# A change to a kernel

A Trainium2 kernel in raw Bass. Each change is traced through the code before it is run; then its result is given, and at the end why.

## The inputs

From the reference program:

~~~python
D_MODEL = 1024
BATCH = 1
SEQ = 256
DEPTH = 2
HEAD_DIM = 64
ROPE_THETA = 10000.0
EPS = 1e-6
SWA_WIDTH = D_MODEL // 2
SWA_Q_HEADS = SWA_WIDTH // HEAD_DIM
SWA_KV_HEADS = SWA_Q_HEADS // 4
SWA_GROUP = SWA_Q_HEADS // SWA_KV_HEADS
WINDOW = 128
BLOCK = 128
DIFF_V_DIM = 2 * HEAD_DIM
DIFF_WIDTH = D_MODEL - SWA_WIDTH
DIFF_HEADS = DIFF_WIDTH // DIFF_V_DIM
MIX_WIDTH = SWA_WIDTH + DIFF_WIDTH
COL_QA = SWA_Q_HEADS * HEAD_DIM
COL_KA = SWA_KV_HEADS * HEAD_DIM
COL_VA = SWA_KV_HEADS * HEAD_DIM
COL_QD = DIFF_HEADS * 2 * HEAD_DIM
COL_KD = DIFF_HEADS * 2 * HEAD_DIM
COL_VD = DIFF_HEADS * DIFF_V_DIM
IN_COLS = COL_QA + COL_KA + COL_VA + COL_QD + COL_KD + COL_VD
SPLITS = [COL_QA, COL_QA + COL_KA, COL_QA + COL_KA + COL_VA,
          COL_QA + COL_KA + COL_VA + COL_QD,
          COL_QA + COL_KA + COL_VA + COL_QD + COL_KD]
D_FF = 3584
N_EXPERTS = 8
TOP_K = 2
MOE_ROWS = 256
N_DENSE = (DEPTH + 1) // 2
N_MOE = DEPTH // 2
N_MOD = 6
def setup_inputs(seed: int = 0) -> dict:
    key = jax.random.key(seed)
    ks = jax.random.split(key, 24)
    f32 = jnp.float32
    nrm = lambda k, shape, s: jax.random.normal(k, shape, f32) * s
    D, F, E = D_MODEL, D_FF, N_EXPERTS
    return {
        "x": nrm(ks[0], (BATCH, SEQ, D), 1.0),
        "c": nrm(ks[1], (BATCH, D), 1.0),
        "positions": jnp.broadcast_to(jnp.arange(SEQ, dtype=jnp.int32)[None, :], (BATCH, SEQ)),
        "ada_w": nrm(ks[2], (DEPTH, D, N_MOD * D), D ** -0.5),
        "ada_b": nrm(ks[3], (DEPTH, N_MOD * D), 0.02),
        "norm_mix_g": 1.0 + nrm(ks[4], (DEPTH, D), 0.02),
        "norm_ffn_g": 1.0 + nrm(ks[5], (DEPTH, D), 0.02),
        "w_in": nrm(ks[6], (DEPTH, D, IN_COLS), D ** -0.5),
        "w_out": nrm(ks[7], (DEPTH, MIX_WIDTH, D), MIX_WIDTH ** -0.5),
        "sink": nrm(ks[8], (DEPTH, SWA_Q_HEADS), 0.5),
        "lam_q1": nrm(ks[9], (DEPTH, HEAD_DIM), 0.1),
        "lam_k1": nrm(ks[10], (DEPTH, HEAD_DIM), 0.1),
        "lam_q2": nrm(ks[11], (DEPTH, HEAD_DIM), 0.1),
        "lam_k2": nrm(ks[12], (DEPTH, HEAD_DIM), 0.1),
        "subln_g": 1.0 + nrm(ks[13], (DEPTH, DIFF_V_DIM), 0.02),
        "ffn_w_gate": nrm(ks[14], (N_DENSE, D, F), D ** -0.5),
        "ffn_w_up": nrm(ks[15], (N_DENSE, D, F), D ** -0.5),
        "ffn_w_down": nrm(ks[16], (N_DENSE, F, D), F ** -0.5),
        "router_w": nrm(ks[17], (N_MOE, D, E), D ** -0.5),
        "moe_w_gate": nrm(ks[18], (N_MOE, E, D, F), D ** -0.5),
        "moe_w_up": nrm(ks[19], (N_MOE, E, D, F), D ** -0.5),
        "moe_w_down": nrm(ks[20], (N_MOE, E, F, D), F ** -0.5),
        "final_g": 1.0 + nrm(ks[21], (D,), 0.02),
    }
def setup_inputs(seed=0):
    import zlib
    import numpy as np
    out = dict(_drawn_inputs(seed))
    spreads = {}
    factors = {'norm_mix_g': 2.72,
     'sink': 64.0,
     'lam_q1': 4.274,
     'lam_q2': 2.974,
     'subln_g': 3.343,
     'final_g': 7.581}
    for name, (base, spread) in spreads.items():
        noise = np.random.default_rng([zlib.crc32(name.encode()), seed]).standard_normal(out[name].shape)
        drawn = base * np.exp(spread * noise) if base else spread * noise
        out[name] = __import__('jax').numpy.asarray(drawn.astype(out[name].dtype))
    for name, factor in factors.items():
        out[name] = (out[name] * factor).astype(out[name].dtype)
    return out
~~~

## The kernel

This version passes the check below. Parts that the changes do not touch are left out, as marked.

~~~python
import math
from contextlib import ExitStack
import numpy as np
import concourse.bass as bass
from concourse import mybir
ALU = mybir.AluOpType
ACT = mybir.ActivationFunctionType
AX_X = mybir.AxisListType.X
F32 = mybir.dt.float32
F32R = mybir.dt.float32r
I32 = mybir.dt.int32
U32 = mybir.dt.uint32
P = 128
D = 1024
SEQ = 256
DEPTH = 2
NT = SEQ // P
KD = D // P
HEAD = 64
# ... lines 20 to 25 left out
D_FF = 3584
BLOCK = 512
NB = D_FF // BLOCK
# ... lines 29 to 36 left out
CH = 4096
PART = CH // 2
PARTS = 6
IN_CHUNKS = 5
OUT_CHUNKS = 2
# ... lines 42 to 51 stand in the diff
FF_BASE = [b + OUT_PARTS for b in OUT_BASE]
UNITS = 16
PAIRS = UNITS // 2
IN_ORDER = [(0, 0), (1, 0), (0, 1), (1, 1)] + [(c, t) for c in range(2, IN_CHUNKS) for t in range(NT)]
OUT_ORDER = [(0, 0), (1, 0), (0, 1), (1, 1)]
OUT_BANK = {(0, 0): 2, (1, 0): 4, (0, 1): 3, (1, 1): 5}
TURNS = 2 * NT
# ... lines 59 to 72 left out
RAW_OF = [(p + (p > 6) + (p > 13)) % RAWS for p in range(CHUNKS)]
# ... lines 74 to 89 left out
HIGH_OF = [p % 3 for p in range(CHUNKS)]
# ... lines 91 to 96 left out
        self.sem, self.n = sem, 0
# ... lines 98 to 101 left out
def plan_ring():
    loads, holder, plan = [0] * RING, [None] * RING, {}
    def put(name, slot, holds):
        plan[name] = (slot, holder[slot], loads[slot] + 16)
        loads[slot] += 16
        holder[slot] = holds
    def mixer(layer, at):
        for c in range(IN_CHUNKS):
            put(("in", layer, c), (at + c) % RING, ("split", IN_BASE[layer] + 2 * c + 2))
# ... lines 111 to 117 stand in the diff
    plan["dense"] = list(loads)
# ... lines 119 to 126 stand in the diff
def build(nc, x_in, c_in, positions, inv_freq, ada_w, ada_b, mix_g, ffn_g, w_in, w_out, sink,
          lam_q1, lam_k1, lam_q2, lam_k2, subln_g, w_gate, w_up, w_down,
          router_w, moe_gate, moe_up, moe_down, final_g, out):
    plan = plan_ring()
    with ExitStack() as ctx:
# ... lines 132 to 136 left out
        def place(name, shape, dtype, at=None):
            words = int(np.prod(shape[1:]))
            size = words * 4
            return nc.alloc_sbuf_tensor_at(name, shape, dtype, offset=region(size) if at is None else at)
        at_raw = region(RING * CH * 4)
        W = place("weights", [P, RING, CH], F32, at_raw)
        Hg = place("weights_hi", [P, 2, CH], F32R)
        Lg = place("weights_lo", [P, 2, CH], F32R)
        at = region(2 * CH * 4)
# ... lines 146 to 154 left out
        xn = place("xn", [P, NT, D], F32)
        hTh = place("hT_hi", [P, KD, SEQ], F32R)
        at_low = region(KD * SEQ * 4)
        hTl = place("hT_lo", [P, KD, SEQ], F32R, at_low)
        xsT = place("xsT", [P, KD, SEQ], F32, at_low)
        at = region(3 * 512 * 4)
        modrow = place("modrow", [P, 3, 512], F32, at)
# ... lines 162 to 167 stand in the diff
        v = place("v", [P, NT, 640], F32, at)
        rope_a = place("rope_a", [P, 512], F32, at + 5120)
        rope_b = place("rope_b", [P, 512], F32, at + 5120 + 2048)
# ... lines 171 to 185 left out
        m_act = place("m_act", [P, D], F32, at + 4 * HU * 4)
        maTh = place("m_actT_hi", [P, 8, P], F32R, at + 8 * HU * 4)
# ... lines 188 to 193 stand in the diff
        before = place("before", [P, P], F32)
        at_mask = region(NT * SEQ * 4)
        mask = place("mask", [P, NT, SEQ], F32, at_mask)
        vcols = place("vcols", [P, 40], F32)
        c_rep = place("c_rep", [P, KD, 32], F32)
# ... lines 199 to 263 left out
        y_rows = nc.dram_tensor("y_rows_of_slots", (N_SLOT, P, D), F32, kind="Internal").ap()
# ... lines 265 to 267 left out
        ps = ctx.enter_context(nc.psum_tensor("ps", [P, 8, 512], F32))
        def sem(name):
            return ctx.enter_context(nc.semaphore(name))
# ... lines 271 to 276 stand in the diff
        hi_done, lo_done, parts_used = sem("hi_done"), sem("lo_done"), sem("parts_used")
        ada_used, mod_ready, cols_ps, cols_ready = sem("ada_used"), sem("mod_ready"), sem("cols_ps"), sem("cols_ready")
        gate_mix, gate_ff = sem("gate_mix"), sem("gate_ff")
        sq_done, ms_done, rstd_done, xn_done = sem("sq_done"), sem("ms_done"), sem("rstd_done"), sem("xn_done")
        tr_ps, tr_copied, tr_hi, tr_lo = sem("tr_ps"), sem("tr_copied"), sem("tr_hi"), sem("tr_lo")
# ... lines 282 to 288 left out
        at_ps, at_hi, at_lo = sem("at_ps"), sem("at_hi"), sem("at_lo")
        x_ffn, tile_ps = sem("x_ffn"), sem("tile_ps")
# ... lines 291 to 352 left out
        def copied(n, i):
            return TURNS * (2 * (n // 3) + (1 if n % 3 else 0)) + i + 1
        def score_rows(par):
            return ps[:, 4 + 2 * par:6 + 2 * par, :].rearrange("p h (e n) -> p (h e) n", e=2)
# ... lines 357 to 362 stand in the diff
            i = c + (IN_CHUNKS if kind == "out" else 0)
            hslot = 2 if (kind, c) == ("out", 1) else i % 2
            for h in range(2):
                if hslot == 2:
                    freed = 0
                elif i >= 2:
# ... lines 369 to 378 left out
        def _(sp):
            def free(holder):
                if holder is None:
                    return
                what, value = holder
                if what == "ada":
                    sp.wait_ge(ada_used, value)
                else:
                    sp.wait_ge(hi_done, value)
                    sp.wait_ge(lo_done, value)
            def load(name, dst, src):
                slot, holder, _ = plan[name]
                free(holder)
                sp.dma_start(dst, src).then_inc(w_loaded[slot], 16)
            def ada(chunks):
                for layer, n in chunks:
                    slot = plan[("ada", layer, n)][0]
                    load(("ada", layer, n), W[:, slot, :].rearrange("p (k n) -> p k n", k=2),
                         ada_v[layer, n // 4, n % 4])
            def columns_in(layer):
                for c in range(IN_CHUNKS):
                    n = 512 if c < IN_CHUNKS - 1 else 256
                    slot = plan[("in", layer, c)][0]
                    load(("in", layer, c), W[:, slot, 0:KD * n].rearrange("p (k n) -> p k n", k=KD),
                         in_v[layer, :, :, 512 * c:512 * c + n])
            def columns_out(layer, c):
                slot = plan[("out", layer, c)][0]
                load(("out", layer, c), W[:, slot, :].rearrange("p (k n) -> p k n", k=KD),
                     out_v[layer, :, :, 512 * c:512 * c + 512])
            def mixer(layer):
                columns_in(layer)
                columns_out(layer, 0)
                ada(ADA_LATER[layer])
# ... lines 412 to 433 stand in the diff
                dst = gu_view(raw[RAW_OF[p]], n)
                for g, view in enumerate((moe_gate_v, moe_up_v)):
                    src = view[bass.ds(e, 1), :, k:k + per, 1024 * n:1024 * n + WIDE[n]]
                    sp.dma_start(dst[:, :, g, :], src.rearrange("a p k n -> p (a k) n")).then_inc(
                        m_loaded[RAW_OF[p]], 16)
            def load_down(e, t, r):
                dst = raw[r][:].rearrange("p (j n) -> p j n", n=D)
                for h in range(2):
                    src = moe_down_v[bass.ds(e, 1), t, :, 2 * h:2 * h + 2, :]
                    sp.dma_start(dst[:, 2 * h:2 * h + 2, :], src.rearrange("a p j n -> p (a j) n")).then_inc(
                        m_loaded[r], 16)
            def store_y(s):
# ... lines 446 to 456 stand in the diff
                    sp.wait_ge(parts_used, IN_BASE[1] + IN_PARTS)
            def slot(s, e, before, first=False):
                def room(p):
                    value = taken_earlier(s, p, RAW_OF)
                    if value is None:
                        first_free(RAW_OF[p])
                    else:
                        sp.wait_ge(m_used, value)
                for n in range(NPH):
# ... lines 466 to 468 left out
                    if n == 2:
# ... lines 470 to 472 left out
                        sp.dma_start(xs_rows[:], x_rows[bass.ds(s + 1, 1)].rearrange("a p n -> p (a n)")).then_inc(
# ... lines 474 to 489 left out
            for dst, src in row_loads:
                sp.dma_start(dst, src).then_inc(rows_loaded, 16)
            ada([(0, n) for n in range(ADA_FIRST)])
# ... lines 493 to 499 stand in the diff
                slot(s + 1, s + 1, s)
            sp.wait_ge(table_ready, 1)
            with sp.Fori(0, MAX_OVER) as o:
                used = sp.value_load(table[0:1, 1, bass.ds(o, 1)], min_val=0, max_val=1)
                with sp.If(used > 0):
                    prior = sp.value_load(table[0:1, 0, bass.ds(o, 1)], min_val=0, max_val=N_EXP - 1)
                    e = sp.value_load(table[0:1, 0, bass.ds(o + 1, 1)], min_val=0, max_val=N_EXP - 1)
# ... lines 507 to 510 left out
            for i in range(2 * NT):
                t, cols = tiles_of(2 * DEPTH)[i // 2], slice(512 * (i % 2), 512 * (i % 2) + 512)
                sp.wait_ge(out_ready, i + 1)
                sp.dma_start(out[0, t * P:t * P + P, cols], xn[:, t, cols]).then_inc(out_written, 16)
            sp.wait_ge(out_written, 16 * 2 * NT)
        @block.gpsimd
        def _(pool):
            pool.memset(ident[:], 0.0).then_inc(setup_done, 1)
            pool.memset(mask[:], 0.0).then_inc(setup_done, 1)
            pool.memset(ones[:], 1.0).then_inc(setup_done, 1)
# ... lines 521 to 535 left out
            for dst, src in const_loads:
                pool.dma_start(dst, src).then_inc(consts_loaded, 16)
            def norm(n):
                for i, t in enumerate(tiles_of(n)):
                    pool.wait_ge(ms_done, NT * n + i + 1)
                    pool.tensor_tensor(rstd[:, t:t + 1], ms[:, t:t + 1], half_neg[:, 0:1], ALU.pow).then_inc(
# ... lines 542 to 548 stand in the diff
                        pool.dma_start(gate[32 * j:32 * j + 32, which, 512 * h:512 * h + 512],
                                       modrow[32 * g:32 * g + 32, r, :]).then_inc(done, 16)
            for layer in range(DEPTH):
# ... lines 552 to 562 left out
            for t in range(NT):
                for r in range(2):
                    i = 2 * t + r
                    pool.indirect_dma_start(
                        out=x_rows_flat, out_offset=bass.IndirectOffsetOnAxis(dest[:, i:i + 1].bitcast(U32), 0),
                        in_=xn[:, t, :], in_offset=None).then_inc(rows_put, 16)
            pool.wait_ge(y_early, 16)
            for t in range(NT):
                for r in range(2):
                    i = 2 * t + r
                    pool.indirect_dma_start(
                        out=yg[:, r, t, :], out_offset=None, in_=y_rows_flat,
                        in_offset=bass.IndirectOffsetOnAxis(dest[:, i:i + 1].bitcast(U32), 0)).then_inc(y_got, 16)
            norm(4)
        @block.scalar
        def _(act):
            for t in range(NT):
                act.dma_start(x[:, t, :], x_in[0, t * P:t * P + P, :]).then_inc(x_loaded, 16)
            for dst, src in bias_loads(0, slice(0, 1)):
                act.dma_start(dst, src).then_inc(bias_loaded, 16)
            for dst, src in step_loads:
                act.dma_start(dst, src, allow_slow_non_contiguous=True).then_inc(steps_loaded, 16)
            act.wait_ge(rows_loaded, 16 * len(row_loads))
            act.activation(vecrows[0:KD, :], vecrows[0:KD, :], ACT.Silu).then_inc(vec_silu, 1)
            def high(q, wslot, hslot, off, n, loaded, freed):
                act.wait_ge(w_loaded[wslot], loaded)
                if not isinstance(freed, int) or freed > 0:
                    act.wait_ge(parts_used, freed)
                act.activation(halves(hslot)[0][:, off:off + n], W[:, wslot, off:off + n],
                               ACT.Copy).then_inc(hi_done, 1)
# ... lines 593 to 595 left out
            def square(n, i):
# ... lines 597 to 599 left out
                act.activation(xn[:, t, :], x[:, t, :], ACT.Square, accum_out=ssq[:, t:t + 1]).then_inc(sq_done, 1)
# ... lines 601 to 606 left out
            def turned_high(n, i):
                if n % 3 == 1:
                    act.wait_ge(tr_ps, TURNS * n + i + 1)
# ... lines 610 to 655 left out
            def dense():
                base, nu = FF_BASE[0], 4
                part = lambda b, i: high_part(base, plan["dense"], b, i)
                def silu(b, i):
                    if i < nu - 1:
                        act.wait_ge(gu_ps, b * (nu - 1) + (i + 1))
                    else:
                        act.wait_ge(parts_used, b * PARTS + (base + 4))
                    act.activation(sg[:, i % 2, :], ps[:, 4 + i % 2, 0:HB], ACT.Silu).then_inc(silu_done, 1)
                def turned(b, i, one_bank):
                    act.wait_ge(at_ps, b * nu + (i + 1))
                    act.activation(aTh[:, i % 2, :, :], turn_bank(i, one_bank).rearrange("p (k n) -> p k n", k=2),
                                   ACT.Copy).then_inc(at_hi, 1)
                def first():
# ... lines 670 to 672 left out
                    turned(0, 0, False)
# ... lines 674 to 676 left out
                    turned(0, 1, False)
                    silu(0, 2)
                    after(0)
                def after(b):
                    part(b + 1, 0)
# ... lines 682 to 689 stand in the diff
                    part(b, 5)
                    silu(b, 0)
                    for i in range(1, nu - 1):
                        turned(b, i - 1, one_bank)
                        silu(b, i)
                def last():
                    b = NB - 1
# ... lines 697 to 701 left out
                    turned(b, nu - 1, True)
# ... lines 703 to 705 left out
                first()
                act.dma_start(x_rows.rearrange("s p n -> p s n"),
# ... lines 708 to 716 stand in the diff
                value = taken_earlier(s, p, HIGH_OF)
                if value is None:
                    act.wait_ge(parts_used, OUT_BASE[1] + (4 if p else 2))
                else:
                    act.wait_ge(m_used, value)
# ... lines 722 to 735 left out
            def first_input():
                for half in range(2):
                    act.wait_ge(gather_ps, half + 1)
# ... lines 739 to 748 left out
                    act.activation(hTh[:, ks, 0:P], xsT[:, ks, P:], ACT.Copy).then_inc(slot_hi if half else first_hi, 1)
# ... lines 750 to 752 left out
            def slot(s, first=False):
# ... lines 754 to 811 left out
            for dst, src in bias_loads(0, slice(1, 3)):
                act.dma_start(dst, src).then_inc(bias_loaded, 16)
# ... lines 814 to 820 left out
            for dst, src in bias_loads(1, slice(0, 1)):
                act.dma_start(dst, src).then_inc(bias_loaded, 16)
# ... lines 823 to 835 left out
            for dst, src in bias_loads(1, slice(1, 3)):
                act.dma_start(dst, src).then_inc(bias_loaded, 16)
# ... lines 838 to 879 left out
        def _(dve):
# ... lines 881 to 883 left out
            def low(q, wslot, hslot, off, n):
                at = slice(off, off + n)
                hi, lo = halves(hslot)
                dve.wait_ge(hi_done, q + 1)
                dve.tensor_tensor(lo[:, at], W[:, wslot, at], hi[:, at].bitcast(F32),
                                  ALU.subtract).then_inc(lo_done, 1)
# ... lines 890 to 915 left out
            def differences():
# ... lines 917 to 923 left out
                for layer in range(DEPTH):
                    start = 0.8 - 0.6 * math.exp(-0.3 * layer)
                    dve.tensor_scalar(neglam[:, layer:layer + 1], neglam[:, layer:layer + 1], -start, None, ALU.add)
# ... lines 927 to 930 left out
            def columns():
                dve.wait_ge(vec_ps, 1)
# ... lines 933 to 942 stand in the diff
                    i = dve.tensor_copy(modc[:, layer, 2 * r:2 * r + 2, :].rearrange("p a (b i) -> p (a b) i", i=4),
                                        ps[:, bank, :].rearrange("p (i g x) -> p g i x", g=4, x=32)[:, :, :, 0])
                then(i)
                for layer, (a, b) in NEW_KINDS[n]:
                    f = 0 if a == 0 else 1
                    g = KD * (1 + 2 * f + layer)
# ... lines 949 to 952 left out
            def mean_square(n, i):
                t = tiles_of(n)[i]
                dve.wait_ge(sq_done, NT * n + i + 1)
                dve.tensor_scalar(ms[:, t:t + 1], ssq[:, t:t + 1], 1.0 / D, EPS, ALU.mult, ALU.add).then_inc(ms_done, 1)
            def normal(n, i):
                t = tiles_of(n)[i]
                dve.wait_ge(rstd_done, NT * n + i + 1)
                if n < 4:
                    dve.tensor_scalar(xn[:, t, :], x[:, t, :], rstd[:, t:t + 1], None, ALU.mult).then_inc(xn_done, 1)
# ... lines 962 to 966 left out
            def turned_copy(n, i):
                layer, f, q = n // 3, 1 if n % 3 else 0, i % 2
                dve.wait_ge(tr_ps, TURNS * n + i + 1)
                if i >= 2:
                    dve.wait_ge(tr_hi, TURNS * n + i - 1)
                    dve.wait_ge(tr_lo, TURNS * n + i - 1)
# ... lines 973 to 977 left out
            def turned_low(n, i):
                dve.wait_ge(tr_hi, TURNS * n + i + 1)
                src = turned_rows(n, i) if n % 3 == 1 else tmp_part(i)
                dve.tensor_tensor(token_part(hTl, i), src, token_part(hTh, i).bitcast(F32),
                                  ALU.subtract).then_inc(tr_lo, 1)
            def rope(layer, c, t):
# ... lines 984 to 991 left out
                bank = ps[:, j % 4, :]
# ... lines 993 to 1018 left out
            def maxima(layer, j):
                u, par, q, m, t = PAIRS * layer + j, j % 2, j % 4, pair(2 * j), j // 4
                dve.wait_ge(s_ps, u + 1)
                rows = score_rows(par)
# ... lines 1023 to 1026 left out
                if m < 4:
# ... lines 1028 to 1030 left out
                    dve.tensor_tensor(by_unit(sinkm[:, q, :]), here[1], by_unit(negm[:, q, :]),
                                      ALU.add).then_inc(max_done, 1)
# ... lines 1033 to 1051 left out
            def head_out(layer, j):
                u, q, m, t = PAIRS * layer + j, j % 4, pair(2 * j), j // 4
                dve.wait_ge(o_ps, 2 * u + 2)
                dst, src = xn[:, t, m * P:m * P + 2 * P], ps[:, j % 2, 0:2 * P]
# ... lines 1056 to 1063 left out
            def attention(layer):
# ... lines 1065 to 1068 left out
                for j in range(PAIRS + 3):
# ... lines 1070 to 1078 left out
                    if j in (5, 9):
# ... lines 1080 to 1082 left out
                        dve.tensor_scalar(ms_d[:, four], ssq_d[:, four], 1.0 / P, EPS, ALU.mult,
                                          ALU.add).then_inc(dms_done, 1)
# ... lines 1085 to 1096 left out
            def mixed(layer, n):
# ... lines 1098 to 1100 left out
                else:
                    dve.wait_ge(parts_used, OUT_BASE[layer] + 2 * c + 2)
                cols = slice(512 * c, 512 * c + 512)
                then(dve.tensor_tensor(tmp_row[:, n % 2, :], ps[:, OUT_BANK[(c, t)], :], gate[:, 0, cols], ALU.mult))
                dve.tensor_tensor(x[:, t, cols], x[:, t, cols], tmp_row[:, n % 2, :], ALU.add).then_inc(x_mixed, 1)
            def low_part(base, b, i):
                low(b * PARTS + (base + i), i // 2, i // 2, (i % 2) * PART, PART)
            def dense():
                base, nu = FF_BASE[0], 4
                part = lambda b, i: low_part(base, b, i)
                def gated(b, i):
                    dve.wait_ge(silu_done, b * nu + (i + 1))
                    dve.tensor_tensor(act_sb[:, i % 2, :], sg[:, i % 2, :], ps[:, 4 + i % 2, HB:2 * HB],
                                      ALU.mult).then_inc(act_done, 1)
                def turned(b, i, one_bank):
                    dve.wait_ge(at_hi, b * nu + (i + 1))
                    dve.tensor_tensor(aTl[:, i % 2, :, :], turn_bank(i, one_bank).rearrange("p (k n) -> p k n", k=2),
                                      aTh[:, i % 2, :, :].bitcast(F32), ALU.subtract).then_inc(at_lo, 1)
                def first():
# ... lines 1120 to 1122 left out
                    turned(0, 0, False)
# ... lines 1124 to 1126 left out
                    gated(0, 1)
                    part(0, 5)
                    turned(0, 1, False)
                    gated(0, 2)
                    after(0)
                def after(b):
# ... lines 1133 to 1154 stand in the diff
                    gated(b, nu - 1)
                    mod_columns(2)
                    turned_copy(3, 0)
                    turned(b, nu - 1, True)
                    turned_copy(3, 1)
                    turned_low(3, 0)
                    low_of("in", 1, 0, 0)
# ... lines 1162 to 1170 stand in the diff
                dve.wait_ge(m_hi, taken(s, p))
                dve.tensor_tensor(raw_lo[r][:], raw[r][:], raw_hi[h][:].bitcast(F32), ALU.subtract).then_inc(m_lo, 1)
            def act_turned(f, wide):
# ... lines 1174 to 1182 left out
            def slot(s, first=False):
                def gated(n):
                    u = WIDE[n] // HU
                    dve.wait_ge(m_silu, s * NPH + (n + 1))
                    dve.tensor_tensor(m_act[:].rearrange("p (u n) -> p u n", n=HU)[:, 0:u, :], m_sg[:, 0:u, :],
                                      ps[:, 2:2 + u, HU:2 * HU], ALU.mult).then_inc(m_act_done, 1)
# ... lines 1189 to 1225 left out
            def last_down(slots):
                half = CH // 2
# ... lines 1228 to 1245 left out
            def last_slot():
                for i in range(2 * NT):
# ... lines 1248 to 1250 left out
                    dve.tensor_tensor(x[:, t, cols], x[:, t, cols], ps[:, 2 + i, :], ALU.add).then_inc(moe_done, 1)
# ... lines 1252 to 1256 left out
            def last_mean(i):
                t = tiles_of(2 * DEPTH)[i]
                dve.wait_ge(half_sq, 2 * i + 2)
                dve.tensor_scalar(ms[:, t:t + 1], ssq_half[:, t, 1:2], ssq_half[:, t, 0:1], EPS,
                                  ALU.add, ALU.add).then_inc(ms_done, 1)
            def dense_out(t):
# ... lines 1263 to 1265 left out
                else:
                    dve.wait_ge(parts_used, FF_BASE[0] + NB * PARTS)
                for h in range(2):
                    cols = slice(512 * h, 512 * h + 512)
                    then(dve.tensor_tensor(tmp_row[:, h, :], ps[:, 2 * t + h, :], gate[:, 1, cols], ALU.mult))
                    dve.tensor_tensor(x[:, t, cols], x[:, t, cols], tmp_row[:, h, :], ALU.add).then_inc(x_ffn, 1)
# ... lines 1272 to 1334 left out
            def split_weights():
                rows = dest_f[:].rearrange("p t r -> p (t r)")
# ... lines 1337 to 1479 left out
        def _(pe):
            def ada_chunk(layer, n, bank=2):
                slot, _, loaded = plan[("ada", layer, n)]
                r, q = n // 4, n % 4
                pe.wait_ge(w_loaded[slot], loaded)
                if q == 0 and layer + r:
                    pe.wait_ge(mod_ready, 3 * layer + r)
                for kk in range(2):
                    k = 2 * q + kk
                    for g in range(4):
                        mm = pe.matmul(ps[32 * g:32 * g + 32, bank, :], c_rep[:, k, :],
                                       W[:, slot, kk * 2048 + g * 512:kk * 2048 + g * 512 + 512],
                                       start=(k == 0), stop=(k == KD - 1))
                mm.then_inc(ada_used, 1)
            def mod_columns(n):
                pe.wait_ge(mod_ready, (1, 3, 4, 6)[n])
# ... lines 1496 to 1506 left out
            def wait_part(q):
                pe.wait_ge(hi_done, q + 1)
                pe.wait_ge(lo_done, q + 1)
# ... lines 1510 to 1513 left out
            def project(kind, layer, c, t, ks=range(KD)):
# ... lines 1515 to 1518 left out
                bank = OUT_BANK[(c, t)] if kind == "out" else IN_ORDER.index((c, t)) % 4
# ... lines 1520 to 1524 left out
                for k in ks:
                    if t == 0 and k % 4 == 0:
                        wait_part(parts[k // 4][0])
                    if c == 0 and k % 4 == 0:
                        pe.wait_ge(tr_lo, TURNS * n + 2 * t + k // 4 + 1)
# ... lines 1530 to 1535 left out
            def attention(layer):
# ... lines 1537 to 1548 left out
                def scores_of(j):
# ... lines 1550 to 1552 left out
                    for e in range(2):
                        m = pair(2 * j + e)
                        for h in range(2):
# ... lines 1556 to 1559 left out
                            rows = slice(HEAD * h, HEAD * h + HEAD)
# ... lines 1561 to 1573 left out
                def values(i):
# ... lines 1575 to 1578 left out
                    for h in range(2 if m < 4 else 1):
                        width = HEAD if m < 4 else P
                        col = (m // 2) * HEAD if m < 4 else P + (m - 4) * P
                        to = (i % 2) * P + h * width
# ... lines 1583 to 1586 left out
                for j in range(PAIRS + 3):
# ... lines 1588 to 1597 left out
                    for c, (of, n) in enumerate(ADA_LATER[layer]):
                        if ADA_STEP[c] == j:
                            ada_chunk(of, n)
                    if j == PAIRS - 1:
                        pe.wait_ge(mix_done, N_DIFF * (NT * layer + 1))
# ... lines 1603 to 1608 stand in the diff
                cols = slice(half * HB, half * HB + HB)
                for k in ks:
                    if i == 0 and k % 2 == 0:
                        wait_part(b * PARTS + (FF_BASE[0] + k // 2))
                    if is_first and half == 0 and k % 4 == 0:
                        pe.wait_ge(tr_lo, TURNS * 2 + 2 * t + k // 4 + 1)
# ... lines 1615 to 1621 left out
            def turn(i, b, one_bank):
                pe.wait_ge(act_done, b * 4 + (i + 1))
                if one_bank:
                    pe.wait_ge(at_lo, b * 4 + i)
                for n in range(2):
                    mm = pe.transpose(turn_bank(i, one_bank)[:, n * P:n * P + P], act_sb[:, i % 2, n * P:n * P + P],
                                      ident[:])
                mm.then_inc(at_ps, 1)
            def down(i, ns, b, is_first, is_last=False):
                half, t = i % 2, i // 2
                if 0 in ns:
                    pe.wait_ge(at_hi, b * 4 + (i + 1))
                    pe.wait_ge(at_lo, b * 4 + (i + 1))
                    if t == 0:
                        wait_part(b * PARTS + (FF_BASE[0] + 4 + half))
# ... lines 1637 to 1646 left out
            def dense():
                low_k, high_k = range(0, KD // 2), range(KD // 2, KD)
                def first():
# ... lines 1650 to 1652 left out
                    turn(0, 0, False)
                    turn_rows_of(2, 2)
                    turn_rows_of(2, 3)
                    gate_up(1, high_k, 0, True)
                    down(0, (0, 1), 0, True)
# ... lines 1658 to 1663 stand in the diff
                    down(0, (0, 1), b, False)
                    after(b, False)
                def after(b, is_first):
                    gate_up(2, low_k, b, is_first)
                    turn(1, b, False)
                    gate_up(2, high_k, b, is_first)
# ... lines 1670 to 1695 stand in the diff
                    mod_columns(2)
                    turn_rows_of(3, 0)
                    down(2, (0,), b, False)
                    turn(3, b, True)
                    turn_rows_of(3, 1)
# ... lines 1701 to 1708 stand in the diff
                    pe.matmul(ps[:, bank, 0:P], ident[:], ident[:], start=True, stop=True)
            def logits(t):
                pe.wait_ge(rw_lo, 1)
                tok = slice(t * P, t * P + P)
                for k in range(KD):
                    if k % 4 == 0:
                        pe.wait_ge(tr_lo, TURNS * 5 + 2 * t + k // 4 + 1)
# ... lines 1716 to 1737 left out
            def wait_chunk(value):
                pe.wait_ge(m_hi, value)
                pe.wait_ge(m_lo, value)
# ... lines 1741 to 1773 left out
            def slot(s, first=False):
# ... lines 1775 to 1838 left out
            def mixed(layer):
                n = 3 * layer
                attention(layer)
                pe.wait_ge(mod_ready, 3 * layer + 3)
# ... lines 1843 to 1904 left out
~~~

## The check

Each version is built for the chip and then run in the instruction-level simulator with its race detector on. The run must end, and the outputs must be finite and agree with the reference within bounds. A version can fail by a data race, a semaphore race, a deadlock, NaN or inf, wrong values, a read of memory that it has not written, or a refusal by the build. The simulator fills memory that was never written with NaN and refuses most reads of bytes that still belong to an earlier tile.

## Change 1, to the kernel above

~~~diff
--- before.py
+++ after.py
@@ -42,10 +42,12 @@
 ADA_CHUNKS = 12
 RING = 3
 ADA_FIRST = 4
-ADA_LATER = [[(layer, n) for n in range(ADA_FIRST, ADA_CHUNKS)] for layer in range(DEPTH)]
+ADA_LATER = [[(0, n) for n in range(ADA_FIRST, ADA_CHUNKS)], []]
 ADA_STEP = [0, 1, 2, 3, 4, 5, 6, 7]
-ADA_DENSE = [(1, n) for n in range(ADA_FIRST)]
-ADA_DENSE_SLOT = [0, 1, 2, 1]
+ROW_BUFFERS = 3
+ROW_ITEMS = 6 * KD
+ITEMS_OF_BLOCK = 10
+ITEMS_AT = ((0, 1), (2,), (3, 4, 5), (6, 7, 8, 9))
 IN_PARTS, OUT_PARTS = 2 * IN_CHUNKS, 2 * OUT_CHUNKS
 IN_BASE = [0, IN_PARTS + OUT_PARTS + NB * PARTS]
 OUT_BASE = [b + IN_PARTS for b in IN_BASE]
@@ -111,7 +113,7 @@
         put(("out", layer, 0), (at + IN_CHUNKS) % RING, ("split", OUT_BASE[layer] + 2))
         for i, (of, n) in enumerate(ADA_LATER[layer]):
             put(("ada", of, n), (at + IN_CHUNKS + 1 + i) % RING, ("ada", ADA_CHUNKS * of + n + 1))
-        put(("out", layer, 1), RING - 1, ("split", OUT_BASE[layer] + 4))
+        put(("out", layer, 1), 0 if layer else RING - 1, ("split", OUT_BASE[layer] + 4))
     for n in range(ADA_FIRST):
         put(("ada", 0, n), n % RING, ("ada", n + 1))
     mixer(0, ADA_FIRST)
@@ -119,8 +121,6 @@
     for c, dmas in enumerate((2, 2, 1)):
         loads[c] += 16 * dmas * NB
         holder[c] = ("split", FF_BASE[0] + PARTS * (NB - 1) + 2 * c + 2)
-    for (of, n), slot in zip(ADA_DENSE, ADA_DENSE_SLOT):
-        put(("ada", of, n), slot, ("ada", ADA_CHUNKS * of + n + 1))
     mixer(1, 0)
     plan["experts"] = list(loads)
     return plan
@@ -162,6 +162,7 @@
         ysb = place("ysb", [P, D], F32, at)
         at = region(2 * D * 4)
         gate = place("gate", [P, 2, D], F32, at)
+        at_gate = at
         xs_rows = place("xs_rows", [P, D], F32, at)
         fing = place("fing", [P, D], F32)
         at = at_work = region(17 * 1024)
@@ -188,6 +189,7 @@
         maTl = place("m_actT_lo", [P, 8, P], F32R, at + 12 * HU * 4)
         at_pick = at + 16 * HU * 4
         pick = place("pick", [P, NT, P], F32, at_pick)
+        row_buf = [place(f"ada_row{i}", [P, D], F32, to) for i, to in enumerate((at + 8192, at + 12288, at_gate))]
         ident = place("ident", [P, P], F32)
         iota_row = place("iota_row", [P, P], F32)
         ones = place("ones", [P, P], F32)
@@ -271,6 +273,8 @@
         w_loaded = [sem(f"w_loaded{i}") for i in range(RING)]
         rows_loaded, x_loaded = sem("rows_loaded"), sem("x_loaded")
         consts_loaded, late_loaded, steps_loaded = sem("consts_loaded"), sem("late_loaded"), sem("steps_loaded")
+        row_loaded = [sem(f"row_loaded{i}") for i in range(ROW_BUFFERS)]
+        rows_summed, acc_ps = sem("rows_summed"), sem("acc_ps")
         bias_loaded, table_ready = sem("bias_loaded"), sem("table_ready")
         setup_done, vec_silu, vec_ps, vec_cols = sem("setup_done"), sem("vec_silu"), sem("vec_ps"), sem("vec_cols")
         arg_ready, sin_done, lam_dot, lam_exp = sem("arg_ready"), sem("sin_done"), sem("lam_dot"), sem("lam_exp")
@@ -357,6 +361,11 @@
         hd_ff = [t[:].rearrange("p (k n) -> p k n", n=D) for t in (Hd, Ld)]
         def halves(hslot):
             return (Hg[:, hslot, :], Lg[:, hslot, :]) if hslot < 2 else (Hd[:], Ld[:])
+        def row_item(m):
+            i = m // KD
+            return i // 2, i % 2, m % KD, xn[:, i % 2, :]
+        def items_of(b):
+            return range(ITEMS_OF_BLOCK * (b - 1), min(ITEMS_OF_BLOCK * b, ROW_ITEMS))
         def straight_parts(kind, layer, c):
             base = IN_BASE[layer] + 2 * c + (IN_PARTS if kind == "out" else 0)
             n = PART if kind == "out" or c < IN_CHUNKS - 1 else PART // 2
@@ -412,22 +421,32 @@
                 columns_out(layer, 1)
             def dense():
                 gate_v, up_v, down_v = dense_v
-                with sp.Fori(0, NB) as j:
+                def row(m):
+                    r, h, kk, _ = row_item(m)
+                    if m == 0:
+                        sp.wait_ge(tr_lo, TURNS * 3)
+                    if m >= ROW_BUFFERS:
+                        sp.wait_ge(rows_summed, m - ROW_BUFFERS + 1)
+                    at = 2 * D * r + D * h
+                    sp.dma_start(row_buf[m % ROW_BUFFERS][:], ada_w[1, kk * P:kk * P + P, at:at + D]).then_inc(
+                        row_loaded[m % ROW_BUFFERS], 16)
+                for b in range(NB):
+                    rows = items_of(b - 1) if b >= 2 else range(0)
                     for c in range(2):
-                        value = j * PARTS + (FF_BASE[0] - PARTS + 2 * c + 2)
+                        value = b * PARTS + (FF_BASE[0] - PARTS + 2 * c + 2)
                         sp.wait_ge(hi_done, value)
                         sp.wait_ge(lo_done, value)
                         dst = W[:, c, :].rearrange("p (k g n) -> p k g n", k=4, g=2)
                         for g, view in enumerate((gate_v, up_v)):
-                            src = view[0, bass.ds(j, 1), :, 4 * c:4 * c + 4, :]
-                            sp.dma_start(dst[:, :, g, :], src.rearrange("b p k n -> p (b k) n")).then_inc(
-                                w_loaded[c], 16)
-                    value = j * PARTS + FF_BASE[0]
+                            sp.dma_start(dst[:, :, g, :], view[0, b, :, 4 * c:4 * c + 4, :]).then_inc(w_loaded[c], 16)
+                    for m in rows[:ROW_BUFFERS]:
+                        row(m)
+                    value = b * PARTS + FF_BASE[0]
                     sp.wait_ge(hi_done, value)
                     sp.wait_ge(lo_done, value)
-                    src = down_v[0, bass.ds(j, 1), :, :, :]
-                    sp.dma_start(W[:, 2, :].rearrange("p (k n) -> p k n", n=D),
-                                 src.rearrange("b p k n -> p (b k) n")).then_inc(w_loaded[2], 16)
+                    sp.dma_start(W[:, 2, :].rearrange("p (k n) -> p k n", n=D), down_v[0, b]).then_inc(w_loaded[2], 16)
+                    for m in rows[ROW_BUFFERS:]:
+                        row(m)
             def load_gate_up(e, n, p):
                 per = CH // (2 * WIDE[n])
                 k = per * GU_AT[n].index(p)
@@ -446,11 +465,10 @@
                 sp.wait_ge(y_ready, s + 1)
                 sp.dma_start(y_rows[bass.ds(s, 1)].rearrange("a p n -> p (a n)"), ysb[:]).then_inc(y_stored, 16)
             def first_free(r):
-                if r < 2:
-                    sp.wait_ge(ada_used, 2 * ADA_CHUNKS)
-                elif r == 2:
-                    sp.wait_ge(hi_done, OUT_BASE[1] + 4)
-                    sp.wait_ge(lo_done, OUT_BASE[1] + 4)
+                if r < 3:
+                    split = (OUT_BASE[1] + 4, OUT_BASE[1], OUT_BASE[1] + 2)[r]
+                    sp.wait_ge(hi_done, split)
+                    sp.wait_ge(lo_done, split)
                 elif r == 4:
                     sp.wait_ge(parts_used, OUT_BASE[1] + 2)
                 else:
@@ -493,7 +511,6 @@
             mixer(0)
             sp.wait_ge(ada_used, ADA_CHUNKS)
             dense()
-            ada(ADA_DENSE)
             mixer(1)
             slot(0, 0, None, True)
             with sp.Fori(0, N_EXP - 1) as s:
@@ -542,7 +559,9 @@
                         rstd_done, 1)
             def spread_gate(layer, which):
                 r, done = 1 + which, (gate_mix, gate_ff)[which]
-                pool.wait_ge(mod_ready, 3 * layer + r + 1)
+                pool.wait_ge(mod_ready, 6 if layer else r + 1)
+                if layer and which:
+                    pool.wait_ge(x_ffn, 2 * NT)
                 for h in range(2):
                     g = 2 * which + h
                     for j in range(4):
@@ -682,8 +701,8 @@
                     turned(b, nu - 2, False)
                     part(b + 1, 1)
                     silu(b, nu - 1)
+                    turned(b, nu - 1, False)
                     part(b + 1, 2)
-                    turned(b, nu - 1, False)
                     part(b + 1, 3)
                 def before_last_units(b, one_bank):
                     part(b, 4)
@@ -708,9 +727,9 @@
                               fing[:].unsqueeze(1).broadcast_to([P, N_SLOT + 1, D])).then_inc(rows_filled, 16)
                 act.dma_start(y_rows[N_EXP - 1:].rearrange("s p n -> p s n"),
                               fing[:].unsqueeze(1).broadcast_to([P, MAX_OVER + 1, D])).then_inc(rows_filled, 16)
-                with act.Fori(0, NB - 2) as j:
-                    before_last_units(j + 1, False)
-                    after(j + 1)
+                for b in range(1, NB - 1):
+                    before_last_units(b, False)
+                    after(b)
                 last()
             def chunk_high(s, p):
                 act.wait_ge(m_loaded[RAW_OF[p]], loaded(s, p))
@@ -933,10 +952,26 @@
                 then(dve.tensor_copy(vcols[:], ps[:, 3, 0:40]))
                 dve.tensor_copy(c_rep[:], vcols[:, 0:KD].unsqueeze(2).broadcast_to([P, KD, 32])).then_inc(vec_cols, 1)
             def mod_round(layer, r):
-                dve.wait_ge(ada_used, ADA_CHUNKS * layer + 4 * r + 4)
+                if layer:
+                    dve.wait_ge(acc_ps, 2 * r + 2)
+                else:
+                    dve.wait_ge(ada_used, 4 * r + 4)
                 dve.wait_ge(bias_loaded, 256 if layer else 128 if r else 64)
-                bank = 7 if (layer, r) == (1, 0) else 2
-                dve.tensor_tensor(modrow[:, r, :], ps[:, bank, :], modrow[:, r, :], ALU.add).then_inc(mod_ready, 1)
+                src = ps[:, 6:8, 256:512] if layer else ps[:, 2, :].rearrange("p (b n) -> p b n", b=2)
+                dst = modrow[:, r, :].rearrange("p (b n) -> p b n", b=2)
+                dve.tensor_tensor(dst, src, dst, ALU.add).then_inc(mod_ready, 1)
+            def sum_row(m):
+                r, h, kk, acc = row_item(m)
+                dve.wait_ge(row_loaded[m % ROW_BUFFERS], 16 * (m // ROW_BUFFERS) + 16)
+                if kk == 0:
+                    if m // KD >= 2:
+                        dve.wait_ge(acc_ps, m // KD - 1)
+                    s = dve.tensor_scalar(acc, row_buf[m % ROW_BUFFERS][:], vcols[:, kk:kk + 1], None, ALU.mult)
+                else:
+                    dve.wait_ge(rows_summed, m)
+                    s = dve.scalar_tensor_tensor(out=acc, in0=row_buf[m % ROW_BUFFERS][:], scalar=vcols[:, kk:kk + 1],
+                                                 in1=acc, op0=ALU.mult, op1=ALU.add)
+                s.then_inc(rows_summed, 1)
             def mod_columns(n):
                 dve.wait_ge(cols_ps, n + 1)
                 for layer, r, bank in COLUMN_ROUNDS[n]:
@@ -1133,22 +1168,33 @@
                     turned(b, nu - 2, False)
                     part(b + 1, 0)
                     gated(b, nu - 1)
+                    turned(b, nu - 1, False)
                     part(b + 1, 1)
-                    turned(b, nu - 1, False)
                     part(b + 1, 2)
                     part(b + 1, 3)
+                def rows_at(b, place):
+                    if 1 <= b < NB - 1:
+                        for m in ITEMS_AT[place]:
+                            if m < len(items_of(b)):
+                                sum_row(items_of(b)[m])
                 def before_last_units(b, one_bank):
                     part(b, 4)
                     part(b, 5)
+                    if b in (3, 5, 6):
+                        mod_round(1, (3, 5, 6).index(b))
                     gated(b, 0)
-                    for i in range(1, nu - 1):
-                        turned(b, i - 1, one_bank)
-                        gated(b, i)
+                    rows_at(b, 0)
+                    turned(b, 0, one_bank)
+                    rows_at(b, 1)
+                    gated(b, 1)
+                    rows_at(b, 2)
+                    turned(b, 1, one_bank)
+                    gated(b, 2)
+                    rows_at(b, 3)
                 def last():
                     b = NB - 1
                     before_last_units(b, True)
                     dense_out(0)
-                    mod_round(1, 0)
                     mean_square(2, 0)
                     turned(b, nu - 2, True)
                     normal(2, 0)
@@ -1162,9 +1208,9 @@
                     turned_low(3, 1)
                     low_of("in", 1, 0, 1)
                 first()
-                with dve.Fori(0, NB - 2) as j:
-                    before_last_units(j + 1, False)
-                    after(j + 1)
+                for b in range(1, NB - 1):
+                    before_last_units(b, False)
+                    after(b)
                 last()
             def chunk_low(s, p):
                 r, h = RAW_OF[p], HIGH_OF[p]
@@ -1603,6 +1649,17 @@
                         pe.wait_ge(exp_done, PAIRS * layer + PAIRS - 1)
                         turn_rows_of(3 * layer + 1, 0)
                         turn_rows_of(3 * layer + 1, 1)
+            def sum_over_rows(i):
+                r, h, _, acc = row_item(KD * i)
+                if r:
+                    pe.wait_ge(mod_ready, 3 + r)
+                pe.wait_ge(rows_summed, KD * (i + 1))
+                for half in range(2):
+                    for g in range(2):
+                        at = 32 * (2 * h + g)
+                        mm = pe.matmul(ps[at:at + 32, 6 + half, 256:512], ones[:, 0:32],
+                                       acc[:, 512 * g + 256 * half:512 * g + 256 * half + 256], start=True, stop=True)
+                mm.then_inc(acc_ps, 1)
             def gate_up(i, ks, b, is_first):
                 half, t = i % 2, i // 2
                 tok = slice(t * P, t * P + P)
@@ -1658,6 +1715,8 @@
                     after(0, True)
                 def one(b):
                     gate_up(0, range(KD), b, False)
+                    if b == 2:
+                        sum_over_rows(0)
                     gate_up(1, low_k, b, False)
                     turn(0, b, False)
                     gate_up(1, high_k, b, False)
@@ -1670,26 +1729,27 @@
                     down(1, (0, 1), b, is_first)
                     gate_up(3, low_k, b, is_first)
                     turn(2, b, False)
+                    if 2 <= b < NB - 1:
+                        sum_over_rows(b - 1)
                     gate_up(3, high_k, b, is_first)
                     down(2, (0,), b, is_first)
                     turn(3, b, False)
                     down(2, (1,), b, is_first)
+                    if b == NB - 2:
+                        sum_over_rows(b)
                     down(3, (0, 1), b, is_first)
                 def last():
                     b = NB - 1
                     gate_up(0, range(KD), b, False)
-                    ada_chunk(*ADA_DENSE[0], 7)
                     gate_up(1, low_k, b, False)
+                    pe.wait_ge(mod_ready, 6)
                     turn(0, b, True)
                     gate_up(1, high_k, b, False)
-                    ada_chunk(*ADA_DENSE[1], 7)
                     down(0, (0, 1), b, False)
                     gate_up(2, low_k, b, False)
                     turn(1, b, True)
                     gate_up(2, high_k, b, False)
-                    ada_chunk(*ADA_DENSE[2], 7)
                     down(1, (0, 1), b, False, True)
-                    ada_chunk(*ADA_DENSE[3], 7)
                     gate_up(3, low_k, b, False)
                     turn(2, b, True)
                     gate_up(3, high_k, b, False)
@@ -1701,8 +1761,8 @@
                     down(2, (1,), b, False)
                     down(3, (0, 1), b, False)
                 first()
-                with pe.Fori(0, NB - 2) as j:
-                    one(j + 1)
+                for b in range(1, NB - 1):
+                    one(b)
                 last()
             def keep(n, bank):
                 for _ in range(n):
~~~

### Trace

1. The diff in order.
- Constants: `ADA_LATER[1]` is emptied; `ROW_ITEMS` = 48, 10 per block, 3 buffers.
- Plan: layer 1's `out 1` goes to slot 0; the dense ada entries go.
- `row_buf` aliases at+8192, at+12288 and `at_gate`; new semaphores `row_loaded[3]`, `rows_summed`, `acc_ps`.
- SP: the dense loop is unrolled, with row loads; `first_free` is altered; `ada(ADA_DENSE)` is removed.
- Pool: `spread_gate` waits change.
- ACT and DVE: `turned(b, nu-1)` moves; loops are unrolled; DVE gains `sum_row` and a changed `mod_round`.
- PE: `sum_over_rows` into banks 6 and 7, columns 256:512; `ada_chunk` calls are removed.

2. Ring. Layer 1 `in` chunks take slots 0,1,2,0,1, `out 0` takes slot 2 and `out 1` takes slot 0. The last holders are therefore OUT_BASE[1]+4, IN_BASE[1]+10 = OUT_BASE[1], and OUT_BASE[1]+2. `first_free` uses `(OUT_BASE[1] + 4, OUT_BASE[1], OUT_BASE[1] + 2)[r]`. The three agree. Dense load counts stay at 2, 2 and 1 DMAs per block.

3. Is the alias storage free? `pick` at at+16*HU*4 and a 17 KiB region fit HU = 256, so the row buffers end at at+16384, where `pick` starts. Row 0 waits `tr_lo` 12, which is after the third set of four turns, hence after the layer 0 mixer, its use of `gate[:, 0]`, and the transposes out of `xn`. The layout lines of the dense buffers are left out; four 2 KiB buffers would end at at+8192. `spread_gate(1,0)` rewrites `gate[:, 0]` only at `mod_ready` 6, which follows all 48 sums. `spread_gate(1,1)` also waits `x_ffn` 4, so `dense_out` has finished with `gate[:, 1]`. Could that wait hold back `norm(2)`? The old waits needed layer 1 rounds 1 and 2, made in the layer 1 mixer, so `norm(2)` must already precede them.

4. Row loads by number. SP block 2 loads items 0..9, block 3 loads 10..19, and block 6 loads 40..47. Item 3 waits `rows_summed` 1 and signals buffer 0 to 32; the consumer waits 16*(3//3)+16 = 32. Items 3..9 follow SP's wait for parts 4 and 5 of block 1, which DVE splits before its first sum. Item 47 uses buffer 2 and value 16*15+16 = 256. No two DMAs on one `row_loaded` semaphore are in flight together. Could item m read an unfinished accumulator? `dve.wait_ge(rows_summed, m)` orders each add behind the previous one on the same engine.

5. Could the sums and PE block each other?
- `sum_over_rows(0)` in block 2 needs 8 sums, done in DVE block 1.
- Item 16, in place 3 of block 2, needs `acc_ps` 1, issued before `turn(0, 2)`.
- `sum_over_rows(1)` needs 16 sums; item 15 is in place 2 of block 2, before `gated(2, 2)`.
- Item 24 in block 3 needs `acc_ps` 2, already reached in block 2.
- `mod_round(1, 0)` in block 3 gives `mod_ready` 4 for `sum_over_rows(2)`.
- Item 40 in block 5 needs 4; `sum_over_rows(3)` came in block 4.
- `sum_over_rows(4)` needs `mod_ready` 5, given at the start of DVE block 5.
- `sum_over_rows(5)` needs 48 sums, all made by place 3 of block 5.
- Block 6's `mod_round` needs 6.
No cycle appears.

6. Values. Column 2048r + 1024h + 512g lands on partition group 2h+g, and `6 + half` holds columns 256*half of that group. `modrow` split as `(b n)` matches. The `vcols[:, kk]` factor matches row block kk, as `c_rep` already uses it. All operands are fp32, with 32-column ones as weights and outputs at partitions 0, 32, 64, 96. Bias: the old `mod_round(1, 0)` already waited 256 within dense, so those loads had to precede it. Whether the left-out layer 1 attention still calls `mod_round` is not printed.

7. Banks 6 and 7 in dense. `down` accumulates through the block loop in banks 0..3, since `dense_out` reads `2 * t + h`. Gate and up use `ps[:, 4 + i % 2, ...]`, all 512 columns of banks 4 and 5. The definition of `turn_bank` is left out, yet its 256 columns have no room outside banks 6 and 7; the choice of columns 256:512 for the sums fits that. Two banks are alternated when `one_bank` is false, by the missing `at_lo` wait in `turn`.

8. Does `mod_round` read a bank while PE writes it? It stands before `gated(b, 0)`, so `turn(0, b)` cannot yet run, and the previous block's turned reads ended before. `sum_over_rows(0)` follows block 1's `down(3)`, which waited `at_hi` and `at_lo` for every turn. Both are ordered.

9. Then `after(2)`: `turn(2, b, False)` increments `at_ps` to 11 and is followed directly by `sum_over_rows(1)`. ACT's `turned(2, 2)` waits `at_ps` 11 and copies that bank, then DVE's `turned` subtracts from it. PE's waits are `rows_summed` 16 and, for r > 0, `mod_ready`. Neither follows those reads: item 15 is summed before `gated(2, 2)`, which itself comes before `turn(2)`. The wait that would cover the reads, `at_hi`/`at_lo` of unit 2, stands in `down(2, (0,))`, after `gate_up(3, high_k)`. So PE writes columns 256:512 of both banks on all four quadrants while ACT, then DVE, may read the other columns of one of them.

10. Do disjoint columns excuse it? The Trainium skill's PSUM page states that a TensorE write and a ScalarE or VectorE access to one bank and quadrant collide even at disjoint columns, and asks for guarding by bank and quadrant. All 128 partitions are read, so the quadrants coincide. The pattern repeats in blocks 3, 4 and 5. In block 5, `sum_over_rows(5)` also follows `turn(3)`, whose readers are awaited only in the later `down(3)`.

11. Weighing: buffers, counts, columns and waits hold where printed. The unordered bank sharing after `turn(2, 2)` is the first fault met, and the engines reach it nearly together. The reservation is that `turn_bank` is unseen and that a detector going by bytes alone would find no overlap. The forecast is a PSUM bank conflict, a data race.

Verdict before the run: it fails with a data race (chance of passing: 44 in 100).

### Result

The version failed with a data race.

~~~text
PsumBankConflict: PSUM bank conflict (core 0): Activation READ(ps) and the earlier PE WRITE(ps) both use PSUM bank 6, partitions 64-95, and nothing orders them: the earlier instruction is PE instruction #1072 and engine Activation is only synchronized with PE instructions through #1071.
Prior Instruction I-5286 :  PE Matmult wait:S[rows_summed]>=16 out=[dt.float32@ps_set+265472:[[4096, 32], [1, 256]]] in=[dt.float32@xn_73_set+1024:[[2048, 128], [1, 256]], dt.float32@ones_109_set:[[128, 128], [1, 32]]] start_tensor_calc=True stop_tensor_calc=True tile_size=(128, 32) tile_position=(0, 64) 
Current Instruction I-1491 : ACT Activation wait:S[at_ps]>=11 out=[dt.float32r@actT_hi_97_set:[[512, 128], [1, 256]]] in=[dt.float32@ps_set+3072:[[4096, 128], [1, 256]], 0, 1, 0] func=ActivationFunctionType.Copy  update:S[at_hi]++1
~~~

## Trying a fix

Step 9 found it. PE #1072, waiting `rows_summed` 16, is `sum_over_rows(1)` writing bank 6, partitions 64-95; ACT's read, waiting `at_ps` 11, is `turned(2, 2)`. Step 10's `sum_over_rows(5)` has the same slip. Each belongs before its `turn`, where `down` has awaited all earlier readers.

~~~diff
--- before.py
+++ after.py
@@ -1729,13 +1729,13 @@
                     down(1, (0, 1), b, is_first)
                     gate_up(3, low_k, b, is_first)
-                    turn(2, b, False)
                     if 2 <= b < NB - 1:
                         sum_over_rows(b - 1)
+                    turn(2, b, False)
                     gate_up(3, high_k, b, is_first)
                     down(2, (0,), b, is_first)
+                    if b == NB - 2:
+                        sum_over_rows(b)
                     turn(3, b, False)
                     down(2, (1,), b, is_first)
-                    if b == NB - 2:
-                        sum_over_rows(b)
                     down(3, (0, 1), b, is_first)
                 def last():
~~~

Before `turn(2, b)`, `down(1)` has awaited unit 1's `at_lo`; before `turn(3, 5)`, `down(2, (0,))` has awaited unit 2's. Later readers wait for `at_ps` raised after the sums. Sums 16, 24, 32, 40 and 48 precede those same `at_lo` increments, so no cycle arises. Counts stay the same. What remains is a hidden fault in the left-out layer 1 lines or in buffer aliases. Chance of passing: 69 in 100.

The patched version passed the check.

The run confirms both moves together, not each alone; the patched version was not run on a chip. They cure the fault: each sum now follows PE's `at_hi` and `at_lo` waits in `down` for every earlier turn, and no wait is added. What goes is a sum running beside ACT's and DVE's reads of the turn before it. `sum_over_rows(0)` needs no move, since it already follows block 1's `down(3)`.

## Why change 1 failed

The deciding rule is bank × quadrant, stated by the message and by the Trainium skill's PSUM page: disjoint columns do not help. Before the change the block loop had no such write; the `ada_chunk` calls into bank 7 stood in `last()`, beside `turn(..., True)`. A chip would be harmed whenever the accesses overlap: the page reports `PSUM_COLLISION`, status 1004 and wrong reads.

The trace in hindsight. Steps 9 and 10 decided it, with the readers awaited only in a later `down`.

Step 9 is wrong in one detail: the write does not fall "on all four quadrants". In `sum_over_rows(1)` `h` is 1, so `at` is 64 and 96, two quadrants per call. The read covers 128 partitions, so the collision stands.

Step 7 inferred the banks of `turn_bank`, whose definition is left out, from the other uses of the banks; the result confirms bank 6, columns 0:256, for unit 2 of block 2. It also settles step 11's doubt: this check goes by bank and partitions, not bytes. The second case, `sum_over_rows(5)` after `turn(3)`, was not reached in the failing version, and the patched version moves it too. Its pass also bears out step 5: the sums and PE do not block each other, even with the sums placed earlier.

To carry over. When a new matmul is placed in spare columns of a PSUM bank that ScalarE or VectorE also reads or writes, check by bank and quadrant rather than by column that each such access is ordered against it: either PE waits for the access before the matmul, or the access waits for the matmul or for a later matmul, transpose or drain on PE.
